# A change to a kernel

A Trainium2 kernel in Tile. Each change is traced through the code before it is run; then its result is given, and at the end why.

## The inputs

From the reference program:

~~~python
D_MODEL = 1024
BATCH = 1
SEQ = 1024
DEPTH = 2
DEC_BATCH = 8
DEC_SEQ = 1
PAST_LEN = 4096
PAGE_SIZE = 128
N_MIXERS = 2
N_META = 16
GLA_HEADS = 4
GLA_DK = D_MODEL // 2 // GLA_HEADS
GLA_DV = D_MODEL // GLA_HEADS
GLA_RANK = 16
GLA_TAU = 16.0
GLA_CHUNK = 64
GLA_IN = 2 * GLA_HEADS * GLA_DK + 2 * GLA_HEADS * GLA_DV + GLA_RANK
DIFF_HEADS = 8
DIFF_DH = D_MODEL // (2 * DIFF_HEADS)
DIFF_DV = 2 * DIFF_DH
DIFF_IN = 2 * (DIFF_HEADS * 2 * DIFF_DH) + DIFF_HEADS * DIFF_DV
ROT_DIM = DIFF_DH // 4
ROPE_THETA = 500000.0
Q_BLOCK = 128
D_FF = 4 * D_MODEL
LN_EPS = 1e-5
DEEPNORM_ALPHA = (2 * DEPTH) ** 0.25
DEEPNORM_BETA = (8 * DEPTH) ** -0.25
N_GLA_LAYERS = (DEPTH + 1) // 2
N_DIFF_LAYERS = DEPTH // 2
kernel_name = "gla_diffattn_hybrid_step"
F32 = jnp.float32
~~~

The reference program's inputs, by name, type and shape:

~~~text
x_prompt: float32 [1, 1024, 1024]
x_sample: float32 [8, 1, 1024]
state_gla: float32 [1, 8, 4, 128, 256]
cache_k: float32 [1, 320, 128, 8, 128]
cache_v: float32 [1, 320, 128, 8, 128]
page_table: int32 [8, 32]
meta_tokens: float32 [16, 1024]
gla_w_in: float32 [1, 1024, 3088]
gla_w_gate: float32 [1, 16, 512]
gla_b_gate: float32 [1, 512]
gla_norm: float32 [1, 256]
gla_w_out: float32 [1, 1024, 1024]
diff_w_in: float32 [1, 1024, 3072]
diff_lambda: float32 [1, 4, 64]
diff_norm: float32 [1, 128]
diff_w_out: float32 [1, 1024, 1024]
mlp_w1: float32 [2, 1024, 4096]
mlp_w2: float32 [2, 4096, 1024]
ln_mix_g: float32 [2, 1024]
ln_mix_b: float32 [2, 1024]
ln_mlp_g: float32 [2, 1024]
ln_mlp_b: float32 [2, 1024]
~~~

## The kernel

This version passes the check below. Parts that the changes do not touch are left out, as marked.

~~~python
import math
from contextlib import ExitStack, contextmanager, nullcontext
import numpy as np
import concourse.bass as bass
import concourse.tile as tile
from concourse import mybir
from concourse.bass import ds
from concourse._compat import with_exitstack
F32 = mybir.dt.float32
F32R = mybir.dt.float32r
U8 = mybir.dt.uint8
I32 = mybir.dt.int32
AF = mybir.ActivationFunctionType
ALU = mybir.AluOpType
AX = mybir.AxisListType
PSUM = bass.MemoryType.PSUM
DRAM = bass.MemoryType.DRAM
P = 128
D = 1024
T = 1024
NB = 8
NM = 16
NS = 8
TS = 32
GH = 4
FF = 4096
NPG = 32
ALPHA = 4.0 ** 0.25
EPS = 1e-5
NEG = -1e30
LAM_INIT = 0.8 - 0.6 * math.exp(-0.3)
PGB = 10
RUN = 4
HOLD = range(212, 228)
HTB = 1
LEVELS = (64, 32, 16, 8, 4, 2, 1)
ROPE_INV = 500000.0 ** (-np.arange(0, 16, 2, dtype=np.float64) / 16)
def _rope(pos):
    ang = pos.astype(np.float32)[:, None] * ROPE_INV.astype(np.float32)[None, :]
    c, s = np.cos(ang), np.sin(ang)
    return np.concatenate([c, c, -s, s], axis=1).astype(np.float32)
# ... lines 42 to 44 left out
    def put(name, a):
        a = np.asarray(a, np.float32).reshape(P, -1)
        at = sum(b.shape[1] for b in out)
        cols[name] = (at, at + a.shape[1])
        out.append(a)
# ... lines 50 to 63 left out
CF, CCOL, CM = _consts()
class Quad:
    def __init__(self, t):
        self.t = t
    def __getitem__(self, at):
        return self.t[2 * at[1] + at[2].start // 512]
class Halves:
    def __init__(self, t):
        self.t = t
    def __getitem__(self, at):
        p, k, s = at
        c = s.start // 512
        t = self.t[c]
        if isinstance(t, list):
            t, k = t[k // 4], k % 4
        return t[p, k, s.start - 512 * c : s.stop - 512 * c]
UP_W = {1: [(0, 0)], 2: [(0, 1)], 5: [(1, 0), (1, 1)], 6: ["run", (0, 0)], 4: [(1, 1)], 3: ["run", (0, 1)], 7: [(0, 0), (1, 0), "new"]}
UP_X = {1: [(0, 0)], 2: [(1, 0)], 5: [(0, 1), (0, 0)], 6: [(1, 1), "run"], 4: [(1, 0), "run"], 3: [(1, 1)], 7: [(0, 1), (1, 1)]}
DOWN_H = {1: [(0, 0)], 2: [(0, 1)], 5: [(1, 0), (1, 1)], 6: [(0, 0), "run"], 3: [(0, 1), "run"], 4: [(1, 1)], 7: [(1, 0), (0, 0)]}
DOWN_W = {1: [(0, 0)], 2: [(1, 0)], 5: [(0, 0), (0, 1)], 6: ["run", (1, 1)], 4: ["run", (1, 0)], 3: [(1, 1)], 7: [(1, 1), (0, 1), "new"]}
@with_exitstack
def hybrid_step(ctx, tc, A, dbg=None, upto=9):
    nc = tc.nc
    V, S, G, TE = nc.vector, nc.scalar, nc.gpsimd, nc.tensor
    dma = nc.sync.dma_start
    def bc(ap, shape, axis):
        return ap.unsqueeze(axis).broadcast_to(shape)
    cp = ctx.enter_context(tc.tile_pool(name="cp", bufs=1))
    wsp = ctx.enter_context(tc.tile_pool(name="wsp", bufs=2))
    wrp = ctx.enter_context(tc.tile_pool(name="wrp", bufs=2))
    banks = {}
    def open_banks(**counts):
        if banks:
            banks["stack"].close()
            banks.clear()
        banks["stack"] = ctx.enter_context(ExitStack())
        for name, n in counts.items():
            banks[name] = banks["stack"].enter_context(tc.tile_pool(name=name, bufs=n, space=PSUM, reuse_waits="tile"))
    open_banks(mm=3, ax=3, sm=2)
    def pairt():
        return banks["pr"].tile([P, 2, 512], F32, name="prt")
    def mmt():
        return banks["mm"].tile([P, 512], F32, name="mmt") if "mm" in banks else pairt()[:, 0]
    def axt():
        return banks["ax"].tile([P, 512], F32, name="axt")
    def smt():
        return banks["sm"].tile([P, 512], F32, name="smt")
    def cload(name, pool=cp):
        a, b = CCOL[name]
        t = pool.tile([P, b - a], F32, name="c_" + name)
        dma(t, A["cf"][:, a:b])
        return t
    dr = ctx.enter_context(tc.tile_pool(name="dr", bufs=1, space=DRAM))
    A["qs"] = dr.tile([NS, D], F32, name="qs")
    A["vs"] = dr.tile([NS, D], F32, name="vs")
    A["xres"] = dr.tile([T, D], F32, name="xres")
    A["sxd"] = dr.tile([P, NB, TS], F32, name="sxd")
    A["qd"] = dr.tile([T, D], F32, name="qd")
    A["srow"] = dr.tile([P, 512], F32, name="srow")
    ident = cload("ident")
    S.preload_act_table_set("natural_log_exp_and_others")
    TH = 512 + NS // 2
    def xh_part(c, i):
        return cp.tile([P, 4, TH], F32R, name="XH%d%d" % (c, i), tag="XH%d%d" % (c, i))
    XH = Halves([[xh_part(c, i) for i in range(2)] for c in range(2)])
    XL = Halves([cp.tile([P, NB, TH], F32R, name="XL%d" % c, tag="XL%d" % c) for c in range(2)])
    Y = cp.tile([P, 8192], F32, name="Y")
    Yt = Y.rearrange("p (t n) -> p t n", n=D)
    Yh = Y.rearrange("p (h t e) -> p h t e", h=GH, e=256)
    mhalf = cp.tile([P, 8], F32, name="mhalf")
    V.memset(mhalf, -0.5)
    lnp = cp.tile([P, 4, 2, NB], F32, name="lnp")
    def unit(n, *srcs):
        hi = wsp.tile([P, 2048], F32R, name="whi")
        lo = wsp.tile([P, 2048], F32R, name="wlo")
        at = 0
        for src in srcs:
            step = 512 // n
            for x in range(0, src.shape[1], step):
                raw = wrp.tile([P, 512], F32, name="raw")
# ... lines 144 to 149 left out
    def kunit(w, c0):
        return unit(256, w.rearrange("(k p) n -> p k n", p=P)[:, :, c0 : c0 + 256])
    def split(hi, lo, src, eng=V):
        S.copy(hi, src)
        return eng.tensor_tensor(lo, src, hi.bitcast(F32), op=ALU.subtract)
    def mm3(ps, ah, al, bh, bl, first, last):
        TE.matmul(ps, ah, bh, start=first, stop=False)
        TE.matmul(ps, ah, bl, start=False, stop=False)
        return TE.matmul(ps, al, bh, start=False, stop=last)
    p1 = ExitStack()
    gp = p1.enter_context(tc.tile_pool(name="gp", bufs=1))
    g2 = p1.enter_context(tc.tile_pool(name="g2", bufs=2))
    g8 = p1.enter_context(tc.tile_pool(name="g8", bufs=5))
    swp = p1.enter_context(tc.tile_pool(name="swp", bufs=2))
    spool = p1.enter_context(tc.tile_pool(name="spool", bufs=1))
    s2p = p1.enter_context(tc.tile_pool(name="s2p", bufs=2))
    def t2():
        return g8.tile([P, 512], F32, name="t2")
    def s4():
        return spool.tile([P, 1024], F32, name="s4")
    def s2():
        return s2p.tile([P, 512], F32, name="s2")
    def swt():
        return swp.tile([P, 2, D], F32, name="swt")
    def sload(src):
        t = swt()
        dma(t.rearrange("p k n -> p (k n)"), src)
        return t.rearrange("p k n -> p (k n)")
    def sload2(w, k, eng=None):
        t = swt()
        swl.append(dma(t, w[k * P : (k + 2) * P, :].rearrange("(k p) n -> p k n", p=P)).ins)
        return t
    swl = []
    sx = gp.tile([P, NB, TS], F32, name="sx")
    masks = gp.tile([P, 5, TS], U8, name="masks")
    Ats = [gp.tile([P, 4, P], F32, name="At%d" % i) for i in range(2)]
    for t in Ats:
        V.memset(t, 0.0)
    ones = gp.tile([P, P], F32, name="ones")
    V.memset(ones, 1.0)
    def x_in(c, j):
        cs = slice(256 * j, 256 * j + 256)
        dma(Yt[:, 4 * c : 4 * c + 4, cs], A["x_prompt"][0, 512 * c : 512 * c + 512, cs].rearrange("(t p) n -> p t n", p=P))
    wi = A["gla_w_in"][0]
    wir = wi.rearrange("(k p) n -> p k n", p=P)
    def qk_unit(h):
        return unit(P, *[wir[:, :, 512 * i + h * P : 512 * i + (h + 1) * P] for i in range(2)])
    qhi = wsp.tile([P, 2048], F32R, name="whi")
    qlo = wsp.tile([P, 2048], F32R, name="wlo")
    qraw = swt().rearrange("p a n -> p (a n)")
    def qk_first(half):
        for i in range(2):
            c = slice(1024 * i + 512 * half, 1024 * i + 512 * half + 512)
            dma(qraw[:, c].rearrange("p (k n) -> p k n", n=P), wir[:, 4 * half : 4 * half + 4, 512 * i : 512 * i + P])
            S.copy(qhi[:, c], qraw[:, c])
            G.tensor_tensor(qlo[:, c], qraw[:, c], qhi[:, c].bitcast(F32), op=ALU.subtract)
# ... lines 206 to 210 left out
    graw = gp.tile([P, NB, 16], F32, name="graw")
# ... lines 212 to 218 left out
    wg = gp.tile([48, 512], F32, name="wg")
# ... lines 220 to 223 left out
    def x_split(c, k):
        ps = axt()
        for i in range(4):
            TE.transpose(ps[:, i * P : (i + 1) * P], Yt[:, 4 * c + i, k * P : (k + 1) * P], ident)
        cs = slice(512 * c, 512 * c + 512)
        split(XH[:, k, cs], XL[:, k, cs], ps)
    gw = gp.tile([P, NB, 48], F32R, name="gw")
# ... lines 231 to 235 left out
    gT = gp.tile([48, 512], F32, name="gT")
    qk = {}
    def evict_qk(c, i, ps):
        t = g2.tile([P, 512], F32, name=("gq", "gk")[i])
        if i == 0:
            S.activation(t, ps, AF.Copy, scale=P ** -0.5)
        else:
            S.copy(t, ps)
        qk[c, i] = t
    def gate_low(c):
        ps = mmt()
        for k in range(NB):
            for i, x in enumerate((XH, XL)):
                TE.matmul(ps[:48, :], gw[:, k, :], x[:, k, 512 * c : 512 * c + 512], start=k + i == 0, stop=k + i == NB)
        ga, gb_, go = ps[32 * c : 32 * c + 16, :], ps[32 - 32 * c : 48 - 32 * c, :], gT[32 * c : 32 * c + 16, :]
        S.copy(go, gb_)
        V.tensor_tensor(go, go, ga, op=ALU.add)
# ... lines 253 to 287 left out
    bg = gp.tile([P, GH], F32, name="bg")
    V.tensor_copy(bg, ps[:, 64:68])
    gn = gp.tile([P, 2], F32, name="gn")
    V.tensor_copy(gn, ps[:, 68:70])
    def proj(h):
        hi, lo = qku if h == 0 else qk_unit(h)
        hv, lv = (w.rearrange("p (i k n) -> p i k n", i=2, n=P) for w in (hi, lo))
        for c in range(h == 0, 2):
            cs = slice(512 * c, 512 * c + 512)
            for i in range(2):
                ps = mmt()
                for k in range(NB):
                    mm3(ps, hv[:, i, k, :], lv[:, i, k, :], XH[:, k, cs], XL[:, k, cs], k == 0, k == NB - 1)
                evict_qk(c, i, ps)
                yield
        hi, lo = v0u if h == 0 else kunit(wi, 1024 + h * 256)
        hv, lv = (w.rearrange("p (k n) -> p k n", n=256) for w in (hi, lo))
        for c in range(2):
            for i2 in range(2):
                ps = mmt()
                for i in range(2):
                    t = 4 * c + 2 * i2 + i
                    for k in range(NB):
                        a = slice(t * P, (t + 1) * P)
                        mm3(ps[:, i * 256 : (i + 1) * 256], XH[:, k, a], XL[:, k, a], hv[:, k, :], lv[:, k, :], k == 0, k == NB - 1)
                S.copy(Yh[:, h, 4 * c + 2 * i2 : 4 * c + 2 * i2 + 2, :].rearrange("p i e -> p (i e)"), ps)
                yield
    def rstd_of(ssum, n, scale, pool):
        r = pool.tile([P, 8], F32, name="rstd")
        V.tensor_scalar(r[: ssum.shape[0], :n], ssum, scale, EPS, ALU.mult, ALU.add)
        G.tensor_tensor(r[: ssum.shape[0], :n], r[: ssum.shape[0], :n], mhalf[: ssum.shape[0], :n], op=ALU.pow)
        return r[: ssum.shape[0], :n]
    def log_gate(z, n, h):
        a = t2()[:, :n]
        S.activation(a, z, AF.Abs, bias=bg[:, h : h + 1])
        S.activation(a, a, AF.Exp, scale=-1.0)
        S.activation(a, a, AF.Ln, bias=1.0)
        m = t2()[:, :n]
        V.tensor_scalar(m, z, bg[:, h : h + 1], 0.0, ALU.add, ALU.min)
        V.tensor_tensor(m, m, a, op=ALU.subtract)
        return m
    def level(b, q, k, u, s, eng):
        sh = [P, b.shape[1] // (2 * s), 2 * s]
        bv = b.rearrange("p (n s) -> p n s", s=2 * s)
        uv = u.rearrange("p (n s) -> p n s", s=2 * s)
        V.tensor_tensor(uv, bv, bv[:, :, s - 1 : s].broadcast_to(sh), op=ALU.subtract)
        S.activation(uv[:, :, :s], uv[:, :, :s], AF.Exp, scale=-1.0 / 16)
        S.activation(uv[:, :, s:], uv[:, :, s:], AF.Exp, scale=1.0 / 16)
        kv = k.rearrange("p (n s) -> p n s", s=2 * s)
        qv = q.rearrange("p (n s) -> p n s", s=2 * s)
        eng.tensor_tensor(uv[:, :, :s], uv[:, :, :s], kv[:, :, :s], op=ALU.mult)
        eng.tensor_tensor(uv[:, :, s:], uv[:, :, s:], qv[:, :, s:], op=ALU.mult)
    gss = gp.tile([P, GH, 8], F32, name="gss")
    def gate_in(h, c):
        pg = axt()
        TE.matmul(pg, wg[32 * c : 32 * c + 16, h * P : (h + 1) * P], gT[32 * c : 32 * c + 16, :], start=True, stop=True)
        return pg
    def decays(h, c, pg, keep=None):
        q, k_ = qk[c, 0], qk[c, 1]
        m = log_gate(pg, 512, h)
        b = g2.tile([P, 512], F32, name="gb")
        for i in range(4):
            a = slice(i * P, (i + 1) * P)
            V.tensor_tensor_scan(b[:, a], ones, m[:, a], 0.0, ALU.mult, ALU.add)
        b4 = b.rearrange("p (i t) -> p i t", t=P)
        At = Ats[c]
        Ad = g2.tile([P, 4, TS], F32, name="gAd")
        def blocks(ps, left, right):
            for i in range(4):
                for x in range(0, P, TS):
                    a = slice(i * P + x, i * P + x + TS)
                    TE.matmul(ps[x : x + TS, i * TS : (i + 1) * TS], left[:, a], right[:, a], start=True, stop=True)
            return ps[:, :128].rearrange("p (i t) -> p i t", t=TS)
        V.tensor_tensor(Ad, blocks(axt(), k_, q), bc(diag, [P, 4, TS], 1), op=ALU.mult)
        for li, s in enumerate(LEVELS):
            u = t2()
            level(b, q, k_, u, s, V)
            ps = axt()
            if s < TS:
                V.copy_predicated(Ad, bc(masks[:, li - 2, :], [P, 4, TS], 1), blocks(ps, u, u))
                continue
            xs_ = (0, 32) if s == 64 else (0, 64)
            for i in range(4):
                for x in xs_:
                    y = 64 if s == 64 else x + TS
                    TE.matmul(ps[x : x + TS, i * s : (i + 1) * s], u[:, i * P + x : i * P + x + TS], u[:, i * P + y : i * P + y + s], start=True, stop=True)
            pv = ps[:, : 4 * s].rearrange("p (i t) -> p i t", i=4)
            if s == 64:
                S.copy(At[:64, :, 64:], pv[:64])
            else:
                for x in xs_:
                    S.copy(At[x : x + TS, :, x + TS : x + 2 * TS], pv[x : x + TS])
        for x in range(0, P, TS):
            V.tensor_copy(At[x : x + TS, :, x : x + TS], Ad[x : x + TS])
        qh = t2() if keep is None else keep[0]
        S.activation(qh, b, AF.Exp, scale=1.0 / 16)
        V.tensor_tensor(qh, qh, q, op=ALU.mult)
        kq = t2()
        V.tensor_tensor(kq.rearrange("p (i t) -> p i t", t=P), b4[:, :, P - 1 : P].broadcast_to([P, 4, P]), b4, op=ALU.subtract)
        S.activation(kq, kq, AF.Exp, scale=1.0 / 16)
        V.tensor_tensor(kq, kq, k_, op=ALU.mult)
        ps = axt()
        for i in range(4):
            a = slice(i * P, (i + 1) * P)
            TE.transpose(ps[:, a], kq[:, a], ident)
        kt = t2() if keep is None else keep[1]
        S.copy(kt, ps)
        eb = g2.tile([P, 4], F32, name="geb")
        S.activation(eb, b4[:, :, P - 1], AF.Exp, scale=1.0 / 16)
        return At, qh, kt, eb
    def advance(h, c, st, At, qh, kt, eb):
        v = Yh[:, h, 4 * c : 4 * c + 4, :]
        for i in range(4):
            a = slice(i * P, (i + 1) * P)
            ps = axt()
            TE.matmul(ps[:, :256], At[:, i, :], v[:, i, :], start=True, stop=False)
            TE.matmul(ps[:, :256], qh[:, a], st, start=False, stop=True)
            TE.matmul(ps[:, 256:], kt[:, a], v[:, i, :], start=True, stop=True)
            sn = g2.tile([P, 256], F32, name="gS")
            V.scalar_tensor_tensor(sn, st, eb[:, i : i + 1], ps[:, 256:], ALU.mult, ALU.add)
            st = sn
            t = 4 * c + i
            S.copy(Yh[:, h, t, :], ps[:, :256])
            S.activation(ps[:, :256], ps[:, :256], AF.Square, accum_out=gss[:, h, t : t + 1])
        return st
    def head_end(h, st):
        dma(A["gla_state_p"][0, 0, h], st)
        rr = rstd_of(gss[:, h, :], 8, 1.0 / 256, g2)
        G.tensor_tensor(Yh[:, h], Yh[:, h], bc(rr, [P, 8, 256], 2), op=ALU.mult)
    first = proj(0)
    parts = []
    def early(c):
        o = 2048 + 1024 * c
        parts.append(decays(0, c, gate_in(0, c), (Y[:, o : o + 512], Y[:, o + 512 : o + 1024])))
    early(0)
    pa, pb = smt(), smt()
    for k in range(NB):
# ... lines 425 to 427 left out
        if k % 2:
            next(first)
        if k == 3:
            early(1)
    for k in range(0, NB, 2):
        w = sload2(wi[:, 2048:3072], k)
        for i in range(2):
            for c in range(GH):
                TE.matmul(pb[c * TS : (c + 1) * TS, :256], sx[:, k + i, :], w[:, i, c * 256 : (c + 1) * 256], start=k + i == 0, stop=k + i == NB - 1)
        next(first, None)
    w_in = swl[-1]
    sqkv = s2()
# ... lines 440 to 444 left out
    sr = spool.tile([P, 256], F32, name="sr")
# ... lines 446 to 454 left out
    sgT = spool.tile([16, TS], F32, name="sgT")
# ... lines 456 to 459 left out
    sqk = spool.tile([P, 256], F32, name="sqk")
# ... lines 461 to 468 left out
    slg = spool.tile([P, GH, TS], F32, name="slg")
    sb = spool.tile([P, GH, TS], F32, name="sb")
# ... lines 471 to 474 left out
    kh = spool.tile([P, GH, TS], F32, name="kh")
# ... lines 476 to 485 left out
    SM = spool.tile([P, GH, 256], F32, name="SM")
# ... lines 487 to 496 left out
    sA = spool.tile([TS, GH, TS], F32, name="sA")
    V.memset(sA, 0.0)
    ps = smt()
    pv = ps[:TS, :128].rearrange("p (h t) -> p h t", t=TS)
    for h in range(GH):
        TE.matmul(pv[:, h, :], skT[:, h, :], sqT[:, h, :], start=True, stop=True)
    V.tensor_tensor(sA, pv, bc(ident[:TS, :TS], [TS, GH, TS], 1), op=ALU.mult)
    for s in (8, 4, 2, 1):
        u = t2()[:, :128]
        level(sb.rearrange("p h t -> p (h t)"), sqk[:, :128], sqk[:, 128:], u, s, V)
        ps = smt()
        pv = ps[:TS, :128].rearrange("p (h t) -> p h t", t=TS)
        uv = u.rearrange("p (h t) -> p h t", t=TS)
        for h in range(GH):
            TE.matmul(pv[:, h, :], uv[:, h, :], uv[:, h, :], start=True, stop=True)
        V.copy_predicated(sA[:NM, :, :NM], bc(masks[:NM, LEVELS.index(s) - 2, :NM], [NM, GH, NM], 1), pv[:NM, :, :NM])
    ses = spool.tile([P, GH, NS], F32, name="ses")
    S.activation(ses, slg[:, :, NM : NM + NS], AF.Exp, scale=1.0 / 16)
    qmk = s4().rearrange("p (h b t) -> p h b t", h=GH, b=NS)
    V.memset(qmk, 0.0)
    V.tensor_tensor(qmk.rearrange("p h b t -> p h (b t)")[:, :, NM : NM + (TS + 1) * (NS - 1) + 1 : TS + 1], sqT[:, :, NM : NM + NS], ses, op=ALU.mult)
    po = smt()
    for h in range(GH):
        TE.matmul(po[h * TS : (h + 1) * TS, :256], sA[:, h, :], sv[:, h * 256 : (h + 1) * 256], start=True, stop=False)
    st2 = spool.tile([P, 2, 1024], F32, name="st2")
    def slot(i):
        t = Y[:, 5120 + 1024 * i : 6144 + 1024 * i] if i < 3 else st2[:, i - 3, :]
        return t.rearrange("p (h e) -> p h e", e=256)
    def state_in(b, i):
        with tc.issue_after(w_in):
            dma(slot(i), A["state_gla"][0, b].rearrange("h d e -> d h e"))
    for b in range(NS):
        state_in(b, b % 5)
        for h in range(GH):
            TE.matmul(po[h * TS : (h + 1) * TS, :256], qmk[:, h, b, :], slot(b % 5)[:, h, :], start=False, stop=b == NS - 1)
    def state_updates():
        for n, (b, i) in enumerate(((5, 0), (6, 1), (7, 2), (3, 3), (4, 4), (0, 3), (1, 4), (2, 3))):
            stt = slot(i)
            if b < 3:
                state_in(b, i)
            vb = Y[:, 4096 + 1024 * (n % 2) : 5120 + 1024 * (n % 2)].rearrange("p (h e) -> p h e", e=256)
            dma(vb.rearrange("p h e -> p (h e)"), A["vs"][b : b + 1, :].broadcast_to([P, D]))
            G.tensor_tensor(vb, vb, bc(skT[:, :, NM + b], [P, GH, 256], 2), op=ALU.mult)
            for h in range(GH):
                V.scalar_tensor_tensor(stt[:, h, :], stt[:, h, :], ses[:, h, b : b + 1], vb[:, h, :], ALU.mult, ALU.add)
            dma(A["gla_state_s"][0, b].rearrange("h d e -> d h e"), stt)
    so = spool.tile([P, 256], F32, name="so")
    ssq = spool.tile([P, 1], F32, name="ssq")
    gnb = s2()[:, :256]
    dma(gnb, A["gla_norm"][0:1, :].broadcast_to([P, 256]))
    V.tensor_tensor(sr, sr, gnb, op=ALU.mult)
    V.tensor_copy(so, po[:, :256])
    S.activation(po[:, 256:], po[:, :256], AF.Square, accum_out=ssq)
    rr = rstd_of(ssq, 1, 1.0 / 256, spool)
    V.scalar_tensor_tensor(so, so, rr, sr, ALU.mult, ALU.mult)
    soT = spool.tile([P, NB, TS], F32, name="soT")
    ps = smt()
    for m in range(2):
        TE.transpose(ps[:, m * P : (m + 1) * P], so[:, m * P : (m + 1) * P], ident)
    V.tensor_copy(soT.rearrange("p (h m) t -> p m h t", m=2), ps[:, :256].rearrange("p (m h t) -> p m h t", m=2, h=GH))
    def s_rows(lhs, w, nk):
        ps = smt()
        for k in range(0, nk, 4):
            ts = [sload2(w, k), sload2(w, k + 2)]
            yield
            for j in (1, 0):
                for i in range(2):
                    for c in range(2):
                        o = (2 * i + c) * TS
                        TE.matmul(ps[o : o + TS, :], lhs[:, k + 2 * j + i, :], ts[j][:, i, c * 512 : (c + 1) * 512], start=k == 0 and j == 1, stop=k == nk - 4 and j == 0)
        return ps
    def s_cols(lhs, w, c0):
        ps = smt()
        for k in range(0, NB, 2):
            ts = [sload(w[x * P : (x + 1) * P, c0 : c0 + 2048]) for x in (k, k + 1)]
            yield
            for j in (1, 0):
                for c in range(4):
                    TE.matmul(ps[c * TS : (c + 1) * TS, :], lhs[:, k + j, :], ts[j][:, c * 512 : (c + 1) * 512], start=k == 0 and j == 1, stop=k == NB - 2 and j == 0)
        return ps
    def s_post(ps, ln, pool):
        sev = ps
        if pool is spool:
            sev = s2()
            V.tensor_copy(sev, ps)
        pt = smt()
        for j in range(4):
            TE.transpose(pt[:, j * P : (j + 1) * P], sev[:, j * P : (j + 1) * P], ident)
        pv = pt.rearrange("p (j q c t) -> p q c j t", j=4, q=2, c=2)
        z = pool.tile([P, NB, TS], F32, name="sz")
        for c in range(2):
            zc = z[:, 4 * c : 4 * c + 4, :]
            V.scalar_tensor_tensor(zc, sx[:, 4 * c : 4 * c + 4, :], ALPHA, pv[:, 0, c], ALU.mult, ALU.add)
            V.tensor_tensor(zc, zc, pv[:, 1, c], op=ALU.add)
        s_ln(z, ln, pool)
    def s_ln(z, ln, pool):
        s1 = pool.tile([P, TS], F32, name="ss1")
        V.tensor_reduce(s1, z.rearrange("p k t -> p t k"), op=ALU.add, axis=AX.X)
        pm = smt()
        TE.matmul(pm[:, :TS], inv, s1, start=True, stop=True)
        V.tensor_tensor(z, z, bc(pm[:, :TS], [P, NB, TS], 1), op=ALU.subtract)
        z2 = s2()[:, : NB * TS].rearrange("p (k t) -> p k t", t=TS)
        V.tensor_tensor(z2, z, z, op=ALU.mult)
        V.tensor_reduce(s1, z2.rearrange("p k t -> p t k"), op=ALU.add, axis=AX.X)
        pm = smt()
        TE.matmul(pm[:, :TS], inv, s1, start=True, stop=True)
        v = pool.tile([P, TS], F32, name="sv_")
        y = pool.tile([P, TS], F32, name="sy_")
        V.tensor_scalar(v, pm[:, :TS], EPS, None, ALU.add)
        S.activation(y, v, AF.Ln)
        S.activation(y, y, AF.Exp, scale=-0.5)
        V.tensor_tensor(v, v, y, op=ALU.mult)
        V.tensor_tensor(v, v, y, op=ALU.mult)
        V.tensor_scalar(v, v, -0.5, 1.5, ALU.mult, ALU.add)
        V.tensor_tensor(y, y, v, op=ALU.mult)
        V.tensor_tensor(z, z, bc(y, [P, NB, TS], 1), op=ALU.mult)
        V.tensor_tensor(z, z, bc(lnp[:, ln, 0, :], [P, NB, TS], 2), op=ALU.mult)
        V.tensor_tensor(sx, z, bc(lnp[:, ln, 1, :], [P, NB, TS], 2), op=ALU.add)
    def rope(dst, src, tab, n, tmp):
        c = bc(tab[:, 0:16], [P, n, 16], 1)
        V.tensor_tensor(dst[:, :, 0:16], src[:, :, 0:16], c, op=ALU.mult)
        V.tensor_tensor(tmp[:, :, 0:8], src[:, :, 8:16], bc(tab[:, 16:24], [P, n, 8], 1), op=ALU.mult)
        V.tensor_tensor(tmp[:, :, 8:16], src[:, :, 0:8], bc(tab[:, 24:32], [P, n, 8], 1), op=ALU.mult)
        V.tensor_tensor(dst[:, :, 0:16], dst[:, :, 0:16], tmp, op=ALU.add)
    wd = A["diff_w_in"][0]
    def small_tokens():
        s_post((yield from s_rows(soT, A["gla_w_out"][0], NB)), 0, spool)
        state_updates()
        shT = s4().rearrange("p (k t) -> p k t", t=TS)
        for half in range(2):
            ps = yield from s_cols(sx, A["mlp_w1"][0], half * 2048)
            r = s2()
            S.activation(r, ps, AF.Relu)
            V.tensor_tensor(r, r, r, op=ALU.mult)
            pt = smt()
            for j in range(4):
                TE.transpose(pt[:, j * P : (j + 1) * P], r[:, j * P : (j + 1) * P], ident)
            V.tensor_copy(shT[:, 16 * half : 16 * half + 16, :].rearrange("p (c j) t -> p c j t", j=4),
                          pt.rearrange("p (j c t) -> p c j t", j=4, c=4))
        s_post((yield from s_rows(shT, A["mlp_w2"][0], 32)), 1, spool)
        pa = yield from s_cols(sx, wd, 0)
        sqkr = s2()
        S.copy(sqkr, pa)
        tmp = s2()[:, :128].rearrange("p (n d) -> p n d", d=16)
        rope(sqkr.rearrange("p (n d) -> p n d", d=64), pa.rearrange("p (n d) -> p n d", d=64), srope, 8, tmp)
        pb = yield from s_rows(sx, wd[:, 2048:3072], NB)
        svv = s2()
        S.copy(svv[64:, :], pb[64:, :])
        S.copy(svv[:64, :], svv[64:, :])
        V.tensor_tensor(svv[:64, :], svv[:64, :], pb[:64, :], op=ALU.add)
        for c in range(2):
            hs = slice(4 * c, 4 * c + 4)
            o = 64 + c * TS
            f = lambda ap: ap.rearrange("t h d -> t (h d)")
            dma(f(A["k_rows_p"][0, 0, 0:NM, hs, :]), sqkr[o : o + NM, :])
            dma(f(A["k_rows_s"][0, :, 0, hs, :]), sqkr[o + NM : o + NM + NS, :])
            dma(f(A["v_rows_p"][0, 0, 0:NM, hs, :]), svv[c * TS : c * TS + NM, :])
            dma(f(A["v_rows_s"][0, :, 0, hs, :]), svv[c * TS + NM : c * TS + NM + NS, :])
            dma(A["qs"][:, c * 512 : (c + 1) * 512], sqkr[c * TS + NM : c * TS + NM + NS, :])
        dma(A["sxd"], sx)
    small = small_tokens()
    def deal():
        next(small, None)
    deal()
    for h in range(1, GH):
        for n, _ in enumerate(proj(h)):
            if n % 2:
                deal()
        st = SM[:, h, :]
        pgs = [gate_in(h, c) for c in range(2)]
        for c in range(2):
            parts = decays(h, c, pgs[c])
            deal()
            st = advance(h, c, st, *parts)
        head_end(h, st)
    fmv = Y.rearrange("p (h c m t) -> p h c m t", h=GH, c=2, m=2)
    for h in range(GH):
        hi, lo = kunit(wi, 2048 + h * 256)
        hv, lv = (w.rearrange("p (k n) -> p k n", n=256) for w in (hi, lo))
        silt = st2.rearrange("p k (c n) -> p k c n", c=2)
        for c in range(2):
            cs = slice(512 * c, 512 * c + 512)
            sil, pts = [], []
            for m in range(2):
                ps = mmt()
                for k in range(NB):
                    ms = slice(m * P, (m + 1) * P)
                    mm3(ps, hv[:, k, ms], lv[:, k, ms], XH[:, k, cs], XL[:, k, cs], k == 0, k == NB - 1)
                s_ = silt[:, m, c, :]
                act = S.activation(s_, ps, AF.Silu).ins
                sil.append(s_)
                pt = axt()
                for i in range(4):
                    TE.transpose(pt[:, i * P : (i + 1) * P], Yh[:, h, 4 * c + i, m * P : (m + 1) * P], ident)
                pts.append(pt)
            deal()
            for m in range(2):
                V.scalar_tensor_tensor(fmv[:, h, c, m, :], pts[m], gn[:, m : m + 1], sil[m], ALU.mult, ALU.mult)
    with tc.issue_after(act):
        S.preload_act_table_set("natural_log_exp_and_others")
    p1.close()
    if upto == 1:
        return dbg(locals())
    kp = ctx.enter_context(tc.tile_pool(name="kp", bufs=1))
    de = ExitStack()
    dp = de.enter_context(tc.tile_pool(name="dp", bufs=1))
    dp2 = de.enter_context(tc.tile_pool(name="dp2", bufs=2))
    pgp = de.enter_context(tc.tile_pool(name="pgp", bufs=PGB))
    bg_at = [10 ** 7]
    @contextmanager
    def background():
        at = tc.cur_priority
        tc.cur_priority = bg_at[0]
        yield
        bg_at[0] = tc.cur_priority
        tc.cur_priority = at
    ptab = dp.tile([NS, NPG], I32, name="ptab")
    dma(ptab, A["page_table"])
    lamv = kp.tile([P, 2], F32, name="lamv")
    lpt = pgp.tile([P, D], F32, name="pg")
    dma(lpt[:, :256], A["diff_lambda"][0].rearrange("a d -> (a d)").unsqueeze(0).broadcast_to([P, 256]))
    lv = lpt[:, :256].rearrange("p (i j d) -> p i j d", i=2, j=2)
    V.tensor_tensor(lpt[:, 256:384].rearrange("p (i d) -> p i d", d=64), lv[:, :, 0, :], lv[:, :, 1, :], op=ALU.mult)
    V.tensor_reduce(lamv, lpt[:, 256:384].rearrange("p (i d) -> p i d", d=64), op=ALU.add, axis=AX.X)
    S.activation(lamv, lamv, AF.Exp)
    V.tensor_tensor(lamv[:, 1:2], lamv[:, 1:2], lamv[:, 0:1], op=ALU.subtract)
    V.tensor_scalar(lamv[:, 1:2], lamv[:, 1:2], LAM_INIT, None, ALU.subtract)
    V.memset(lamv[:, 0:1], 1.0)
    gathers = []
    def page(cache, b, n):
        with tc.issue_after(gathers[-4]) if len(gathers) > 3 else nullcontext():
            r = nc.sync.value_load(ptab[b : b + 1, n : n + 1], min_val=0, max_val=A["cache_k"].shape[1] - 1)
        t = pgp.tile([P, D], F32, name="pg")
        gathers.append(dma(t, A[cache][0, ds(r, 1)].rearrange("a p h d -> (a p) (h d)")).ins)
        return t
    other = cload("other", dp)
    own = dp.tile([NS, 16], F32, name="own")
    qk8 = [pgp.tile([P, D], F32, name="pg")[:NS, :] for i in range(2)]
    dma(qk8[0], A["qs"])
    dma(qk8[1], A["k_rows_s"][0, :, 0].rearrange("b h d -> b (h d)"))
    V.tensor_tensor(qk8[0], qk8[0], qk8[1], op=ALU.mult)
    V.tensor_reduce(own, qk8[0].rearrange("p (h d) -> p h d", d=64), op=ALU.add, axis=AX.X)
    one1 = kp.tile([P, 1], F32, name="one")
    V.memset(one1, 1.0)
    one = one1.broadcast_to([P, P])
    oT = kp.tile([P, 8, NS], F32, name="oT")
    def k_start(b):
        sc = dp2.tile([P, NPG + 1, 16], F32, name="sc")
        qb = dp.tile([P, D], F32, name="qb")
        with background():
            dma(qb, A["qs"][b : b + 1, :].broadcast_to([P, D]))
            V.memset(sc[:, NPG, :], NEG)
            V.tensor_scalar(sc[:NS, NPG, :], own, other[:NS, b : b + 1], None, ALU.add)
        return sc, qb
    def k_page(b, n, sc, qb):
        with background():
            pg = page("cache_k", b, n)
            eng, after = (G, steps_g) if n % 4 == 3 else (V, steps_v)
            with tc.issue_after(after[-1]) if (b == 0 and n < 24 and after) or HOLD.start <= NPG * b + n < NPG * (HOLD.start // NPG + 1) else nullcontext():
                eng.tensor_tensor(pg, pg, qb, op=ALU.mult)
            return V.tensor_reduce(sc[:, n, :], pg.rearrange("p (h d) -> p h d", d=64), op=ALU.add, axis=AX.X).ins
    def soft(sc):
        mx = dp.tile([P, 16], F32, name="mx")
# ... lines 760 to 762 left out
        m1 = dp.tile([16, 1], F32, name="m1")
# ... lines 764 to 771 left out
        cf = dp.tile([P, 16], F32, name="cf")
# ... lines 773 to 779 left out
    def v_load(b, n):
        with background():
            if n < NPG:
                return page("cache_v", b, n)
            pg = pgp.tile([P, D], F32, name="pg")
            G.memset(pg[:32], 0.0)
            dma(pg[:NS], A["v_rows_s"][0, :, 0].rearrange("b h d -> b (h d)"))
            return pg
    def v_pages(pages, w, acc, behind):
        for n, pg in pages:
            r = slice(0, P if n < NPG else 32)
            for i in range(4):
                m = TE.matmul(acc[i * TS : i * TS + 16, :256], w[r, n, :], pg[r, i * 256 : (i + 1) * 256], start=n == 0, stop=n == NPG).ins
                if behind is not None:
                    tc.add_manual_dep(m, behind.name, mybir.DependencyInfo(mybir.DependencyClass.NoSync, mybir.DependencyReason.DATA), reason="order")
                    behind = None
    def v_end(b, acc):
        ev = pgp.tile([P, D], F32, name="pg")[:, :256]
        G.memset(ev, 0.0)
        for i in range(4):
            S.copy(ev[i * TS : i * TS + 16, :], acc[i * TS : i * TS + 16, :256])
        pt = smt()
        for j in range(2):
            TE.transpose(pt[:, j * P : (j + 1) * P], ev[:, j * P : (j + 1) * P], ident)
        for j in range(2):
            V.tensor_copy(oT[:, j : 8 : 2, b], pt[:, 130 * j : 130 * j + 36 * 3 + 1 : 36])
    def decode():
        ks = None
        for b in range(NS + 1):
# ... lines 809 to 815 left out
            for n in range(NPG):
                if b == 0 or NPG * b + n in HOLD:
                    yield b
                if b < NS:
                    k = k_page(b, n, *ks)
# ... lines 821 to 834 left out
    def w_out(w, scaled, side=None):
        units = {}
        n = 0
        for u, c in ((0, 0), (1, 0), (0, 1), (1, 1), (2, 0), (3, 0), (2, 1), (3, 1)):
# ... lines 839 to 841 left out
            for i2 in range(2):
# ... lines 843 to 854 left out
                if side and (n == 4 if scaled else n < 12):
                    next(side)
                n += 1
                if u % 2:
                    for t in (t0, t0 + 1):
                        yield t, u // 2
    def ln_stats(pool):
        st = pool.tile([P, 8, 2, 6], F32, name="bst")
        mv = pool.tile([P, 8, 2], F32, name="bmv")
        rs = pool.tile([P, 2, 8], F32, name="brs")
        return st, mv, rs
# ... lines 866 to 905 left out
    def alpha_row(v, op):
        for j in range(4):
            hs = slice(256 * j, 256 * j + 256)
            r = ht.tile([P, 256], F32, name="ht")
            dma(r, v[:, hs].broadcast_to([P, 256]))
            for t in (0, 4):
# ... lines 912 to 915 left out
                else:
                    V.scalar_tensor_tensor(y, rb, ALPHA, y, ALU.mult, ALU.add)
            yield j
    def mlp(side):
        w1, w2 = A["mlp_w1"][0], A["mlp_w2"][0]
        for g in range(8):
# ... lines 922 to 940 left out
            elif g < 5:
                next(beta)
            us = [None, None]
            if g < 7:
# ... lines 945 to 947 left out
            for n, (u, t) in enumerate(order):
# ... lines 949 to 957 left out
                if g == 0 and n % 2 == 0:
                    next(side, None)
                if g == 7:
                    yield t, u
            if g == 0:
                next(x for x in side if x)
    e = ExitStack()
    hp = e.enter_context(tc.tile_pool(name="hp", bufs=1))
    ht = e.enter_context(tc.tile_pool(name="ht", bufs=HTB))
    HH = hp.tile([P, 4, T], F32R, name="HH")
    HL = hp.tile([P, 4, T], F32R, name="HL")
# ... lines 969 to 978 left out
    rp = e.enter_context(tc.tile_pool(name="rp", bufs=1))
    qt = e.enter_context(tc.tile_pool(name="qt", bufs=3))
    ht = e.enter_context(tc.tile_pool(name="qht", bufs=2))
    gs = kp.tile([P, 1], F32, name="gs")
# ... lines 983 to 987 left out
    rqp = er.enter_context(tc.tile_pool(name="rqp", bufs=2, side="right"))
    def load_qk(h):
        raw = rqp.tile([P, 2, 8, P], F32, name="rqk")
        km = rqp.tile([NM, P], F32, name="rkm")
        kr = A["k_rows_p"][0, 0, :, h, :]
        dma(km, kr[:NM])
        dma(raw[:, 0], kr[NM:].rearrange("(t p) d -> p t d", p=P))
        dma(raw[:, 1], qd[:, h * P : (h + 1) * P].rearrange("(t p) d -> p t d", p=P))
        return raw, km
    def prep(h, raw, km):
# ... lines 998 to 1004 left out
        for x, (hi, lo), at, c in ((kx, ks, NM, 0), (kx, ks, NM, 1), (qx, qs, 0, 1), (qx, qs, 0, 0)):
# ... lines 1006 to 1009 left out
            split(hi[:, cs], lo[:, cs], ps)
            yield ks, qs
    units, outs = {}, []
    for u, t2_ in ((u, t) for u in range(12) for t in range(4)):
# ... lines 1014 to 1025 left out
        o = qt.tile([P, 2, 256], F32, name="qo")
# ... lines 1027 to 1029 left out
        if u < 8:
            tmp = qt.tile([P, 2, 4, 16], F32, name="qr")
# ... lines 1032 to 1043 left out
        dma(dst.rearrange("(i p) n -> p i n", p=P), o)
        next(paged, None)
        if (u, t2_) == (3, 3):
            with tc.issue_after(steps_v[-1]):
# ... lines 1048 to 1060 left out
    a1 = e.enter_context(tc.tile_pool(name="a1", bufs=1, reuse_waits="tile"))
    a2 = e.enter_context(tc.tile_pool(name="a2", bufs=4, reuse_waits="tile"))
    a3 = e.enter_context(tc.tile_pool(name="a3", bufs=6, reuse_waits="tile"))
    scp = e.enter_context(tc.tile_pool(name="scp", bufs=5, reuse_waits="tile"))
    CW = 448
    cm = a1.tile([P, CW], F32, name="cmask")
# ... lines 1067 to 1069 left out
    oss = a1.tile([P, 8, 8], F32, name="oss")
    ls = a1.tile([P, 8, 8, 2], F32, name="ls")
    vms = [a1.tile([P, P], F32, name="vm%d" % i) for i in range(2)]
    for x in vms:
        G.memset(x, 0.0)
    xa = [cp.tile([P, 4 * TH], F32, name="XA%d" % c, tag="XH%d1" % c) for c in range(2)]
    def load_v(h):
        vr = A["v_rows_p"][0, 0, :, h, :]
        vx = xa[h % 2][:, :1024].rearrange("p (t d) -> p t d", d=P)
        vm = vms[h % 2]
        dma(vm[:NM], vr[:NM])
        dma(vx, vr[NM:].rearrange("(t p) d -> p t d", p=P))
        return vm, vx
    def front(h, t, ks, qs):
        W = NM + P * (t + 1)
# ... lines 1085 to 1087 left out
        sc_ = scp.tile([P, 2, NM + T], F32, name="as")
        st = a3.tile([P, 2, 2], F32, name="ast")
# ... lines 1090 to 1109 left out
    def back(t, sc_, out, vm, vx):
        keys = [(0, vm)] + [(NM + j * P, vx[:, j, :]) for j in range(t + 1)]
        ats = []
        for j0 in range(0, t + 2, 4):
# ... lines 1114 to 1118 left out
            at = a3.tile([P, 4, P], F32, name="aT")
# ... lines 1120 to 1124 left out
    def o_norm(ts, hs):
        n, m = ts.stop - ts.start, hs.stop - hs.start
        r = a2.tile([P, 8, 2], F32, name="orr")[:, :n, :m]
        l0 = ls[:, ts, hs, 0]
        V.scalar_tensor_tensor(r, l0, EPS, l0, ALU.mult, ALU.mult)
        V.scalar_tensor_tensor(r, oss[:, ts, hs], 1.0 / P, r, ALU.mult, ALU.add)
        G.tensor_tensor(r, r, bc(mhalf[:, :n], [P, n, m], 2), op=ALU.pow)
        for x in range(0, n, 4 // m if n > 4 else n):
            a = slice(ts.start + x, ts.start + x + (4 // m if n > 4 else n))
            V.tensor_tensor(Yd[:, a, hs], Yd[:, a, hs], bc(r[:, a.start - ts.start : a.stop - ts.start], [P, a.stop - a.start, m, P], 3), op=ALU.mult)
    def o_fm(h, c):
        cs = slice(512 * c, 512 * c + 512)
        ps = axt()
        for i in range(4):
            TE.transpose(ps[:, i * P : (i + 1) * P], Yt[:, 4 * c + i, h * P : (h + 1) * P], ident)
        S.activation(XH[:, h, cs], ps, AF.Copy, scale=gs)
        V.scalar_tensor_tensor(XL[:, h, cs], ps, gs, XH[:, h, cs].bitcast(F32), ALU.mult, ALU.subtract)
    open_banks(pr=2, ax=2, sm=2)
    oq = a1.tile([P, 8, NS], F32, name="zoq")
# ... lines 1144 to 1149 left out
    def samples_rows():
# ... lines 1151 to 1154 left out
        def rows(k):
            t = a1.tile([P, D], F32, name="sw%d" % (k % 2))
            dma(t, wd_[k * P : (k + 1) * P, :])
            return t
        ws = [rows(0), rows(1)]
        yield
        ps = smt()
        for k in range(0, NB, 2):
# ... lines 1163 to 1166 left out
            if k + 2 < NB:
                ws += [rows(k + 2), rows(k + 3)]
                yield
        sev = xa[0][:, 1280:1792]
        S.copy(sev, ps)
        dma(A["srow"], sev)
        yield
    srows = samples_rows()
    heads, vals, todo = {0: head}, {0: load_v(0)}, []
    steps = [(h, n, t) for h in range(8) for n, t in enumerate((3, 2, 1, 0, 7, 6, 5, 4) if h == 7 else (7, 1, 5, 3, 6, 0, 4, 2))]
    for step in steps + [None] * 0:
        if step:
            h, n, t = step
            if h < 7:
                if n == 0:
                    nxt = prep(h + 1, *raws[h + 1])
                for _ in range((1, 1, 2)[n] if n < 3 else 0):
                    heads[h + 1] = next(nxt)
                if n == 3:
                    vals[h + 1] = load_v(h + 1)
                elif n == 5 and h < 6:
                    raws.append(load_qk(h + 2))
            if h == 3 and n == 7 or h == 4 and n < 4:
                next(srows)
            todo.append((step, front(h, t, *heads[h])))
        if step and len(todo) <= 0:
# ... lines 1193 to 1198 left out
        if n % 4 == 3:
            ts = (slice(0, 4), slice(4, 8))[n // 4] if h == 7 else slice(t % 2, 8, 2)
            S.copy(Yd[:, ts, h], po.rearrange("p (t e) -> p t e", e=P))
            for i in range(4):
                x = po[:, i * P : (i + 1) * P]
                j = ts.start + i * (ts.step or 1)
                S.activation(x, x, AF.Square, accum_out=oss[:, j, h : h + 1])
        if n == 3 and h == 7:
# ... lines 1207 to 1222 left out
    hp = e.enter_context(tc.tile_pool(name="hp", bufs=1))
    ht = e.enter_context(tc.tile_pool(name="ht", bufs=HTB))
    rwp = e.enter_context(tc.tile_pool(name="rwp", bufs=5))
# ... lines 1226 to 1228 left out
    CH = TH // 2
    HF = hp.tile([P, NB, 2, TH], F32, name="HF")
    RX = hp.tile([P, 4 * TH], F32, name="RX")
    RW = hp.tile([P, 4, 512], F32, name="RW")
    RP = hp.tile([P, 4, 512], F32, name="RP")
    grow = RP[:, 0:2, :].rearrange("p a n -> p (a n)")
    dma(grow, A["ln_mix_g"][1:2].broadcast_to([P, D]))
    XR = []
    def xr(c):
        if c == len(XR):
            XR.append(cp.tile([P, NB, TH], F32, name="XR%d" % c, tag="XL%d" % c))
        return XR[c]
    sx = hp.tile([P, NB, TS], F32, name="sx")
    dma(sx, A["sxd"])
    inv = cload("inv", hp)
    def rawt():
        return rwp.tile([P, 512], F32, name="rw")
    def sload2(w, k):
        t = [rawt() for i in range(4)]
        for i in range(4):
            dma(t[i], w[(k + i // 2) * P : (k + i // 2 + 1) * P, i % 2 * 512 : (i % 2 + 1) * 512])
        return Quad(t)
    spare = []
    def s2():
        if spare:
            spare.append(spare.pop(0))
            return spare[-1]
        return rawt()
    def samples():
        sev = s2()
        dma(sev, A["srow"])
        s_post(sev, 2, hp)
        yield
    stats = ln_stats(hp)
    normalize(w_out(A["diff_w_out"][0], True, samples()), stats, lambda c: to_fm(c, 2, xr))
# ... lines 1264 to 1268 left out
    hs = hp.tile([P, NB, TS], F32, name="hs")
    V.memset(hs, 0.0)
    acc = [smt(), smt()]
    XF = [xr(c).rearrange("p k n -> p (k n)") for c in range(2)]
    fg, fb = (XF[1][:, 1024 * i : 1024 * (i + 1)] for i in range(2))
    def last(t, mv, rs):
        y, out = Yt[:, t, :], A["y_prompt"][0, t * P : (t + 1) * P, :]
        if t not in (2, 3):
            V.tensor_tensor(y, y, fg, op=ALU.mult)
            nc.gpsimd.dma_start(out, y, accum_op=ALU.add)
            return
        for h in range(2):
            c = slice(512 * h, 512 * h + 512)
            V.scalar_tensor_tensor(y[:, c], y[:, c], mv[:, t, 0:1], fg[:, c], ALU.subtract, ALU.mult)
            V.scalar_tensor_tensor(y[:, c], y[:, c], rs[:, 0, t : t + 1], fb[:, c], ALU.mult, ALU.add)
            dma(out[:, c], y[:, c])
    def samples_out():
        z = hp.tile([P, NB, TS], F32, name="sz")
# ... lines 1287 to 1326 left out
    def weight_operand(terms, quarter, side=None):
        hi, lo = (wsp.tile([P, 2048], F32R, name=n).rearrange("p (k n) -> p k n", n=512) for n in ("whi", "wlo"))
        run = terms[0] == "run"
        own = []
        def src(q, k):
            w, r0, c0 = quarter(*q)
            return w[r0 + k * P : r0 + (k + 1) * P, c0 : c0 + 512]
        for k in range(4):
            if run or (len(terms) > 1 and terms[-1] != "new"):
                t = RW[:, k, :]
            else:
                count[1] += 1
                t = wrp.tile([P, 512], F32, name="raw") if count[1] % 7 in (0, 3) else rawt()
# ... lines 1340 to 1354 left out
    def operands(g, up, i):
        if up:
            left = weight_operand(UP_W[i], lambda h, k: (w1, 512 * k, 1024 * g + 512 * h))
            right = chip_operand(UP_X[i], lambda k, c: xr(c)[:, 4 * k : 4 * k + 4, :], TH, RX)
            return left, right
        def beside(k, t):
            r, u = beside.quarter
            TE.matmul(acc[u][k * TS : (k + 1) * TS, :], hs[:, 4 * r + k, :], t, start=g == 0 and i in (1, 3), stop=g == 3 and r == 1)
        beside.quarter = ({1: (0, 0), 3: (1, 1), 7: (0, 1), 2: (1, 0)} if g < 3 else {1: (0, 0), 5: (0, 1), 6: (1, 0), 7: (1, 1)}).get(i)
        left = chip_operand(DOWN_H[i], lambda c, k: HF[:, 4 * k : 4 * k + 4, c, :512], 512, XF[0][:, : 4 * TH] if g == 3 and i == 7 else RX)
        right = weight_operand(DOWN_W[i], lambda k, u: (w2, 1024 * g + 512 * k, 512 * u), beside if beside.quarter else None)
        return left, right
    def hidden(h, c, m):
        x = HF[:, 4 * h + m, c, :]
        S.activation(x, x, AF.Relu)
        S.activation(x, x, AF.Square)
        S.copy(hs[:, 4 * h + m, 4 * c : 4 * c + 4], x[:, 512:])
# ... lines 1372 to 1399 left out
    DOWN = {1: [(0, 0)], 6: [(0, 1)], 7: [(1, 1), (1, 0)], 4: [(1, 0)], 5: [(1, 1), (0, 1)], 3: [(0, 1)], 2: [(0, 0)]}
# ... lines 1401 to 1405 left out
        def add(out, x, y, op=ALU.add):
            steps_v.append(V.tensor_tensor(out, x, y, op=op).ins)
# ... lines 1408 to 1417 left out
    def mlp1():
# ... lines 1419 to 1424 left out
        for at, (g, up, i) in enumerate(seq):
            now = nxt
            if not up and i == 1:
                if g == 0:
                    beta = alpha_row(A["ln_mix_b"][1:2], ALU.add)
                else:
                    for _ in range(2):
                        next(beta, None)
            for t in range(4):
                if t == 2 and at + 1 < len(seq):
# ... lines 1435 to 1449 left out
                if g == 3:
                    for c, u in {7: [(1, 1)], 4: [(1, 0)], 3: [(0, 1)], 2: [(0, 0)]}.get(i, ()):
                        yield 4 * c + t, u
            if g == 3 and not up and i == 7:
                samples_out()
# ... lines 1455 to 1465 left out
_INS = ["x_prompt", "x_sample", "state_gla", "cache_k", "cache_v", "page_table", "meta_tokens", "gla_w_in", "gla_w_gate",
        "gla_b_gate", "gla_norm", "gla_w_out", "diff_w_in", "diff_lambda", "diff_norm", "diff_w_out", "mlp_w1", "mlp_w2",
        "ln_mix_g", "ln_mix_b", "ln_mlp_g", "ln_mlp_b"]
_OUTS = [("y_prompt", (1, T, D)), ("y_sample", (NS, 1, D)), ("gla_state_p", (1, 1, GH, P, 256)), ("gla_state_s", (1, NS, GH, P, 256)),
         ("k_rows_p", (1, 1, NM + T, 8, P)), ("v_rows_p", (1, 1, NM + T, 8, P)), ("k_rows_s", (1, NS, 1, 8, P)), ("v_rows_s", (1, NS, 1, 8, P))]
def kernel(**inputs):
# ... lines 1472 to 1478 left out
    for name, a in arrays.items():
        A[name[3:]] = nc.dram_tensor(name, a.shape, mybir.dt.from_np(a.dtype), kind="ExternalInput").ap()
    for name, shape in _OUTS:
        A[name] = nc.dram_tensor("out_" + name, shape, F32, kind="ExternalOutput").ap()
# ... lines 1483 to 1487 left out
~~~

## The check

Each version is built for the chip and then run in the instruction-level simulator with its race detector on. The run must end, and the outputs must be finite and agree with the reference within bounds. A version can fail by a data race, a semaphore race, a deadlock, NaN or inf, wrong values, a read of memory that it has not written, or a refusal by the build. The simulator fills memory that was never written with NaN and refuses most reads of bytes that still belong to an earlier tile. Tile gives a tile its slot at its first write; tiles of one tag take their slots in the order in which the code first writes them, while other ready work may be reordered; a deadlock over slots is found when the kernel is built.

## Change 1, to the kernel above

~~~diff
--- before.py
+++ after.py
@@ -540,6 +540,7 @@
             for h in range(GH):
                 V.scalar_tensor_tensor(stt[:, h, :], stt[:, h, :], ses[:, h, b : b + 1], vb[:, h, :], ALU.mult, ALU.add)
             dma(A["gla_state_s"][0, b].rearrange("h d e -> d h e"), stt)
+            yield
     so = spool.tile([P, 256], F32, name="so")
     ssq = spool.tile([P, 1], F32, name="ssq")
     gnb = s2()[:, :256]
@@ -621,7 +622,6 @@
     wd = A["diff_w_in"][0]
     def small_tokens():
         s_post((yield from s_rows(soT, A["gla_w_out"][0], NB)), 0, spool)
-        state_updates()
         shT = s4().rearrange("p (k t) -> p k t", t=TS)
         for half in range(2):
             ps = yield from s_cols(sx, A["mlp_w1"][0], half * 2048)
@@ -654,19 +654,21 @@
             dma(f(A["v_rows_s"][0, :, 0, hs, :]), svv[c * TS + NM : c * TS + NM + NS, :])
             dma(A["qs"][:, c * 512 : (c + 1) * 512], sqkr[c * TS + NM : c * TS + NM + NS, :])
         dma(A["sxd"], sx)
-    small = small_tokens()
+    small, updates = small_tokens(), state_updates()
     def deal():
         next(small, None)
     deal()
     for h in range(1, GH):
         for n, _ in enumerate(proj(h)):
+            next(updates, None)
             if n % 2:
                 deal()
         st = SM[:, h, :]
         pgs = [gate_in(h, c) for c in range(2)]
         for c in range(2):
             parts = decays(h, c, pgs[c])
-            deal()
+            if c or h == 1:
+                deal()
             st = advance(h, c, st, *parts)
         head_end(h, st)
     fmv = Y.rearrange("p (h c m t) -> p h c m t", h=GH, c=2, m=2)
@@ -692,6 +694,8 @@
             deal()
             for m in range(2):
                 V.scalar_tensor_tensor(fmv[:, h, c, m, :], pts[m], gn[:, m : m + 1], sil[m], ALU.mult, ALU.mult)
+    for _ in small:
+        pass
     with tc.issue_after(act):
         S.preload_act_table_set("natural_log_exp_and_others")
     p1.close()
~~~

### Trace

1. Hunks in order.
   - `state_updates` gains a `yield` after each of its 8 trips. It touches Y columns 4096..8192, `st2`, `ses`, `skT`, DRAM `vs`, `state_gla` and `gla_state_s`.
   - `small_tokens` loses the call `state_updates()`.
   - `small, updates` are both created, and each trip of `proj(h)` runs `next(updates, None)`.
   - `deal()` between `decays` and `advance` now runs only when `c or h == 1`.
   - `for _ in small: pass` comes before the ACT table preload and `p1.close()`.

2. Do all eight updates run? For h = 1, `range(h == 0, 2)` is 0, 1, so `proj(1)` yields 2 x 2 times for q/k and 2 x 2 times for v, 8 in all. The loop body calls `next(updates, None)` 8 times. Call 1 runs (5,0), call 4 runs (3,3), call 8 runs (2,3), whose store `dma(A["gla_state_s"]...)` precedes the yield. At h = 2 the first call gets None. Eight trips meet eight calls.

3. Do the updates meet v of another head in Y? `Yh[:, h]` covers 2048h..2048h+2047. `proj(1)` writes 2048..4095. Slots 0, 1, 2 cover 5120, 6144 and 7168 upward; `vb` covers 4096..5119 or 5120..6143. These are disjoint from head 1. Head 2 begins at 4096, but the h = 2 loop body starts after call 8, so its writes are later in code order, and Tile orders them behind the tracked accesses to Y.

4. Is a state lost inside the updates? The po loop leaves b = 5, 6, 7, 3, 4 in slots 0..4. Trip n = 0 reads slot 0 with `vb` at 4096. Trip n = 1 puts `vb` at 5120, which is slot 0, already stored by n = 0. Trip n = 5 reloads b = 0 into slot 3, after n = 3 stored b = 3; n = 6 reloads slot 4 after n = 4; n = 7 reloads slot 3 after n = 5. All are accesses to Y or `st2`, in the unchanged order.

5. Do `skT`, `ses` and `vs` stay alive until call 8? `ses` is a `spool` tile with its own tag. The line that defines `skT` is left out; the printed `level(...)` call uses `sqk` as the q and k halves, and `sqk` is a `spool` tile of its own tag. The deals at n = 1, 3, 5, 7 allocate `sz`, `ss1`, `sv_`, `sy_`, the `s2` tag, `s4` and `swt`, none being `ses` or `sqk`. If `skT` sat in a rotating `s2` tile, four more calls could matter, but the old code already ran `s_post`, which takes several `s2` tiles, before the updates read it.

6. Does `small` finish? Yields: `s_rows` over 8 gives 2; two `s_cols` give 8; `s_rows` over 32 gives 8; `s_cols` gives 4; the last `s_rows` gives 2. The sum is 24, so 25 calls end it. Deals now: 1 + (4 + 2) + (4 + 1) + (4 + 1) = 17, and 4 x 2 = 8 in the gate loop, 25 in all. The last deal, at h = 3, c = 1, runs to `dma(A["sxd"], sx)`. The drain finds an ended generator. Hence the late rebinding of `sx`, `inv`, `s2` and `sload2` comes after the last use, and nothing touches `spool` after `p1.close()`.

7. What moves because of two fewer deals? The 19th call, holding `s_post(..., 1, spool)`, used to be the last in the head loop and is now at gate h = 0, c = 1. Its `Ln` and `Exp` now fall among `Silu` calls. The Trainium skill's ScalarE page warns that a function missing from the active set yields garbage without a fault, but says a back-end pass places a load before each activation that needs one. `Silu` itself has no explicit preload in this loop, so correctness does not hang on the preload line; the cost is table switches.

8. Can slots block? `swt` has two buffers and each deal fills two and reads them on the next call; nobody else takes `swt` there. The `sm` banks are taken only by `small` in these loops, while `proj` takes `mm` and `decays` takes `ax`. `state_updates` allocates no pool tile, so no first-write order changes for a tag. Its `issue_after(w_in)` names an SP instruction already traced.

9. Is `st2` still busy when the gate writes `silt`? Its last store is in call 8, well before, and the ACT write waits on that tracked read. Operands and engines of the updates are unchanged: GpSimd reads SBUF only.

10. Weighing: no fault was found. The riskiest new access is the `vb` write at 5120..6143 in call 8, close to head 2's v; the eight yields of `proj(1)` close it. The forecast is a pass.

Verdict before the run: it passes the check (chance of passing: 90 in 100).

### Result

The version passed the check. It also gave the right result on a Trainium2 chip.

## Why change 1 passed

A near version produced NaN or inf:

~~~text
NonfiniteError: qs_75 has 131072 nan elements, 100%
~~~

From that version to this one:

~~~diff
--- before.py
+++ after.py
@@ -668,5 +668,5 @@
         for c in range(2):
             parts = decays(h, c, pgs[c])
-            if c:
+            if c or h == 1:
                 deal()
             st = advance(h, c, st, *parts)
@@ -695,4 +695,6 @@
             for m in range(2):
                 V.scalar_tensor_tensor(fmv[:, h, c, m, :], pts[m], gn[:, m : m + 1], sil[m], ALU.mult, ALU.mult)
+    for _ in small:
+        pass
     with tc.issue_after(act):
         S.preload_act_table_set("natural_log_exp_and_others")
~~~

The place most likely to break is the length of `small_tokens`. It yields 2 + 4 + 4 + 8 + 4 + 2 = 24 times, so a 25th call is needed to run its tail, which writes `A["qs"]`, `A["sxd"]` and the K and V rows of the small tokens. The unchanged kernel made 1 + 3 x (4 + 2) + 8 = 27 calls. The passing version makes 1 + 6 + 5 + 5 + 8 = 25, because `if c or h == 1:` keeps one extra deal.

With `if c:` and no drain, the near version makes 1 + 3 x 5 + 8 = 24 calls. The generator stops at its last yield, the tail never enters the program, and `qs` is never written. The message fits: 131072 is 128 x 1024, the size of `dma(qb, A["qs"][b : b + 1, :].broadcast_to([P, D]))`, so that read is likely the one reported.

The rule comes from the code: a generator's remaining statements are emitted only if it is resumed. That memory which was never written is filled with NaN is a stated simulator rule.

By count `for _ in small: pass` finds nothing left here. It would also cover `if c:` alone (not run). `updates` is safe separately: eight trips, eight yields of `proj(1)`.

The trace in hindsight. The forecast was right, and step 6 decided it: 24 yields, 25 calls, an ended generator at the drain. The near version's failure confirms that one call fewer loses the tail. Step 10 nevertheless ranked the `vb` write as the riskiest access.

Step 5 is false in "four more calls could matter". The old updates ran inside the third call; the eighth update now follows calls 1 to 4, since the deal at n = 7 comes after `next(updates, None)`. Only one whole call was added ahead of it.

Step 5 also rests on the left-out definition of `skT`. The pass settles that doubt, and those of steps 3, 4, 8 and 9, for this version.

To carry over. When a change removes calls that advance a generator emitting instructions, count its yields plus one against the calls that remain, and check which later reads depend on the code after its last yield.
